# A change to a kernel

A Trainium2 kernel in Tile for eight cores. Each change is traced through the code before it is run; then its result is given, and at the end why.

## The inputs

From the reference program:

~~~python
D_MODEL = 1024
BATCH = 1
SEQ = 1024
DEPTH = 1
PLE_DIM = 256
CONV_DIM = D_MODEL
CONV_K = 3
RET_HEADS = 8
RET_DK = D_MODEL // 16
RET_DV = 2 * RET_DK
QK_W = RET_HEADS * RET_DK
V_W = RET_HEADS * RET_DV
RET_CHUNK = 128
ROPE_BASE = 10000.0
N_GROUPS = 4
EXPERTS_PER_GROUP = 8
N_EXPERTS = N_GROUPS * EXPERTS_PER_GROUP
TOP_K_IN_GROUP = 2
D_EXPERT = D_MODEL // 2
MOE_BLOCK = 128
EPS = 1e-6
W_IN_WIDTHS = (CONV_DIM, CONV_DIM, CONV_DIM, QK_W, QK_W, V_W, V_W, D_MODEL, D_MODEL)
W_IN_TOTAL = sum(W_IN_WIDTHS)
kernel_name = 'hybrid_conv_retention_hmoe'
_drawn_inputs = setup_float32
def setup_float32(seed: int = 0) -> dict:
    key = jax.random.key(0)
    ks = jax.random.split(key, 24)
    f32 = jnp.float32
    def nrm(k, shape, scale):
        return jax.random.normal(k, shape, f32) * scale
    def gain(k, shape):
        return 1.0 + 0.02 * jax.random.normal(k, shape, f32)
    L = DEPTH
    return {
        'x': nrm(ks[0], (BATCH, SEQ, D_MODEL), 1.0),
        'p': nrm(ks[1], (DEPTH, BATCH, SEQ, PLE_DIM), 1.0),
        'g_mix': gain(ks[2], (L, D_MODEL)),
        'w_in': nrm(ks[3], (L, D_MODEL, W_IN_TOTAL), D_MODEL ** -0.5),
        'conv_w': nrm(ks[4], (L, CONV_K, CONV_DIM), CONV_K ** -0.5),
        'g_ret': gain(ks[5], (L, V_W)),
        'w_out_conv': nrm(ks[6], (L, CONV_DIM, D_MODEL), CONV_DIM ** -0.5),
        'w_out_ret': nrm(ks[7], (L, V_W, D_MODEL), V_W ** -0.5),
        'w_o': nrm(ks[8], (L, D_MODEL, D_MODEL), D_MODEL ** -0.5),
        'g_moe': gain(ks[9], (L, D_MODEL)),
        'w_rg': nrm(ks[10], (L, D_MODEL, N_GROUPS), D_MODEL ** -0.5),
        'b_rg': nrm(ks[11], (L, N_GROUPS), 0.01),
        'w_re': nrm(ks[12], (L, D_MODEL, N_EXPERTS), D_MODEL ** -0.5),
        'b_re': nrm(ks[13], (L, N_EXPERTS), 0.01),
        'w_exp_gate': nrm(ks[14], (L, N_EXPERTS, D_MODEL, D_EXPERT), D_MODEL ** -0.5),
        'w_exp_up': nrm(ks[15], (L, N_EXPERTS, D_MODEL, D_EXPERT), D_MODEL ** -0.5),
        'w_exp_down': nrm(ks[16], (L, N_EXPERTS, D_EXPERT, D_MODEL), D_EXPERT ** -0.5),
        'g_ple_in': gain(ks[17], (L, D_MODEL)),
        'w_ple_gate': nrm(ks[18], (L, D_MODEL, D_MODEL), D_MODEL ** -0.5),
        'w_ple_proj': nrm(ks[19], (L, PLE_DIM, D_MODEL), PLE_DIM ** -0.5),
        'g_ple_post': gain(ks[20], (L, D_MODEL)),
        'g_final': gain(ks[21], (D_MODEL,)),
    }
def setup_float32(seed=0):
    import zlib
    import numpy as np
    out = dict(_drawn_inputs(seed))
    spreads = {}
    factors = {'g_ret': 4.861,
     'b_rg': 19.622,
     'b_re': 12.433,
     'g_ple_in': 22.902,
     'g_ple_post': 23.034,
     'g_final': 7.538,
     'g_moe': 3.354}
    for name, (base, spread) in spreads.items():
        noise = np.random.default_rng([zlib.crc32(name.encode()), seed]).standard_normal(out[name].shape)
        drawn = base * np.exp(spread * noise) if base else spread * noise
        out[name] = __import__('jax').numpy.asarray(drawn.astype(out[name].dtype))
    for name, factor in factors.items():
        out[name] = (out[name] * factor).astype(out[name].dtype)
    return out
def setup_inputs():
    return {k: jnp.asarray(v).astype(jnp.bfloat16) for k, v in setup_float32(0).items()}
~~~

## The kernel

This version passes the check below. Parts that the changes do not touch are left out, as marked.

~~~python
from contextlib import ExitStack
# ... lines 2 to 7 stand in the diff
BF = mybir.dt.bfloat16
F16 = mybir.dt.float16
F32 = mybir.dt.float32
# ... lines 11 to 17 stand in the diff
    return {
        "x": (None, ALL, None),
        "p": (None, None, ALL, None),
        "conv_w": (None, None, ALL),
        "g_ret": (None, ALL),
# ... lines 23 to 26 left out
def _tables():
    inv = (np.float32(10000.0) ** (-np.arange(0, 64, 2, dtype=np.float32) / np.float32(64))).astype(np.float32)
    ang = np.arange(1024, dtype=np.float32)[:, None] * inv[None, :]
    rope = np.stack([np.cos(ang).T, np.sin(ang).T], axis=1)
    rope = np.ascontiguousarray(np.concatenate([rope, rope]))
# ... lines 32 to 45 left out
    ident = np.eye(128, dtype=np.float16)
    upper = (i[:, None] < i[None, :]).astype(np.float16)
    iota = np.broadcast_to(np.arange(1, C + 1, dtype=np.float16), (128, C))
    c16 = np.ascontiguousarray(np.concatenate([ident, upper, iota], axis=1))
    return rope, rot, head, c16
def kernel(tc, ins, outs):
# ... lines 52 to 57 left out
    pid = nc.sync.partition_id()
    order = tc.manual_schedule(engines={mybir.EngineType.PE, mybir.EngineType.Activation, mybir.EngineType.DVE, mybir.EngineType.SP, mybir.EngineType.Pool})
    SYNC = mybir.DependencyInfo(mybir.DependencyClass.Sync, mybir.DependencyReason.DATA)
    def after(inst, earlier):
        tc.add_manual_dep(inst.ins, earlier.ins.name, SYNC, reason="load held back for an exchange")
    with ExitStack() as st:
        st.enter_context(order)
        pers = st.enter_context(tc.sbuf_pool(name="pers", bufs=1))
# ... lines 66 to 69 left out
        s1p = s1.__enter__()
        def bank(dt=F32, n=512):
            return psp.tile([128, n], dt, tag="ps", name="ps")
        def halves():
            return [(hf, slice(hf * 512, (hf + 1) * 512)) for hf in range(2)]
        def c4(ap):
            return ap.rearrange("p (c t) -> p c t", c=4)
        def flat(ap):
            return ap.rearrange("p c t -> p (c t)")
        x_sb = pers.tile([128, 1024], BF, name="x_sb")
        nc.sync.dma_start(out=x_sb[:], in_=ins["x"][0])
        c16 = pers.tile([128, 256 + C], F16, name="c16")
# ... lines 82 to 109 stand in the diff
        ones_bf = pers.tile([128, 128], BF, name="ones_bf")
        nc.vector.memset(ones_bf[:], 1.0)
        junk = pers.tile([128, 1024], BF, name="junk")
        cu = s1p.tile([128, 1026], F16, name="cu")
        nc.vector.memset(cu[:, 0:2], 0.0)
        def sumsq(src, nm):
            a = pers.tile([128, 2], F32, name="ss_" + nm)
            nc.scalar.activation(junk[:, 0:512], src[:, 0:512], AF.Square, accum_out=a[:, 0:1])
            nc.vector.scalar_tensor_tensor(junk[:, 512:1024], src[:, 512:1024], 1.0, src[:, 512:1024], op0=ALU.mult, op1=ALU.mult, accum_out=a[:, 1:2])
            return a
        def rstd(a, n, nm):
            r = pers.tile([128, 1], F32, name="r_" + nm)
            nc.vector.tensor_tensor(r[:], a[:, 0:1], a[:, 1:2], op=ALU.add)
            nc.scalar.activation(r[:], r[:], AF.Sqrt, bias=eps[:], scale=1.0 / n)
            nc.vector.reciprocal(r[:], r[:])
            return r
# ... lines 126 to 131 stand in the diff
        nc.vector.scalar_tensor_tensor(dg[:, 1, :], ident, r0[:], dg[:, 0, :], op0=ALU.mult, op1=ALU.subtract)
        idb = pers.tile([128, 128], BF, name="idb")
# ... lines 134 to 145 stand in the diff
            pt = bank()
            for i in range(2):
                k = 2 * j + i
                for lo in range(2):
# ... lines 150 to 156 stand in the diff
                inc = cc.remote_dma_broadcast_einops(hT[:, :, s, :], hTs[:, s, :], remote_sem=cc.sems[j], repeat="R p k t -> S p R k t")
                cc.wait_inc(cc.sems[j], inc, acquire=[hT[:, :, s, :]])
        nc.gpsimd.tensor_copy(rope[64:128], rope[0:64])
        after(load_w("v"), last_h)
        rot = s1p.tile([128, 128], F16, name="rot")
        nc.sync.dma_start(out=rot[:], in_=rot_d[:, :])
        load_w("c")
        hc = s1p.tile([128, 258], F32, name="hc")
        nc.sync.dma_start(out=hc[:], in_=head_d[bass.ds(pid, 1)].rearrange("o p f -> p (o f)"))
# ... lines 166 to 168 left out
        load_w("mr")
        bulk = []
        def big(dst, src, gate=None):
            d = nc.sync.dma_start(out=dst, in_=src)
            if len(bulk) >= 2:
                after(d, bulk[-2])
            if gate is not None:
                after(d, gate)
            bulk.append(d)
# ... lines 178 to 185 stand in the diff
        w_o = load_big(ins["w_o"][0], "big2", "w_o")
        w_r = pers.tile([128, 8, 36], BF, name="w_r")
# ... lines 188 to 203 stand in the diff
                    nc.tensor.matmul(c4(pss[hf][:]), lhsT=wt[n][:, k, :], rhs=hT[:, 4 * hf:4 * hf + 4, k, :], start=k == 0, stop=k == 7)
        def fmajor(n):
            pss = [bank(), bank()]
            fmajor_k(n, pss, range(8))
            return pss
        def a2a(src, nm):
            dst = s3p.tile([128, 8, 128], F16, name=nm)
            with tc.collective(replica_groups=G8, shared_outs=[dst[:]], sems=1) as cc:
# ... lines 212 to 228 stand in the diff
            fmajor_k("u", ps_u, (2 * j, 2 * j + 1))
        qk16 = s1p.tile([128, 1024], F16, tag="qk16", name="qk16")
        qkc = s1p.tile([128, 1024], F32, tag="qkc", name="qkc")
        for hf, sl in halves():
            nc.scalar.copy(qk16[:, sl], ps_qk[hf][:])
            nc.vector.tensor_tensor(qkc[:, sl], ps_qk[hf][:], rope[:, 0, sl], op=ALU.mult)
        u16 = s1p.tile([128, 1024], F16, tag="u16", name="u16")
        for hf, sl in halves():
            nc.scalar.copy(u16[:, sl], ps_u[hf][:])
        qkr = s1p.tile([64, 2, 1024], F16, name="qkr")
        rtmp = s1p.tile([128, 1024], F32, tag="rtmp", name="rtmp")
# ... lines 240 to 247 left out
        for hf, sl in halves():
            pr = bank()
# ... lines 250 to 259 left out
        for hf, sl in halves():
# ... lines 261 to 267 left out
        for hf in range(2):
            psc = bank()
            for c in range(4):
                sl = slice((4 * hf + c) * 128, (4 * hf + c + 1) * 128)
                nc.tensor.matmul(psc[:, c * 128:(c + 1) * 128], lhsT=qkr[:, 1, sl], rhs=qkr[:, 0, sl], start=True, stop=True)
            nc.vector.tensor_tensor(sm[:, 4 * hf:4 * hf + 4, :], c4(psc[:]), hc[:, 0:128].unsqueeze(1).to_broadcast([128, 4, 128]), op=ALU.mult)
        ps_b = fmajor("b")
        acc = s1p.tile([128, 1024], F16, tag="u16", name="acc")
        nc.vector.tensor_scalar(acc[:], cu[:, 2:1026], cols[:, 11:12], None, op0=ALU.mult)
        nc.vector.scalar_tensor_tensor(acc[:], cu[:, 1:1025], cols[:, 10:11], acc[:], op0=ALU.mult, op1=ALU.add)
        nc.vector.scalar_tensor_tensor(acc[:], cu[:, 0:1024], cols[:, 9:10], acc[:], op0=ALU.mult, op1=ALU.add)
        z = s1p.tile([128, 8, 128], F16, tag="z", name="z")
# ... lines 280 to 285 stand in the diff
        for c in range(7):
            nc.tensor.matmul(kvs[c // 4][0:64, (c % 4) * 128:(c % 4 + 1) * 128], lhsT=kd[:, c, :], rhs=v_tok[:, c, :], start=True, stop=True)
        nc.vector.tensor_copy(sts[:, 1, :], kvs[0][0:64, 0:128])
        for c in range(1, 7):
            nc.vector.scalar_tensor_tensor(sts[:, c + 1, :], sts[:, c, :], hc[0:64, 257:258],
                                           kvs[c // 4][0:64, (c % 4) * 128:(c % 4 + 1) * 128], op0=ALU.mult, op1=ALU.add)
        nc.vector.tensor_copy(st16[:, 1:8, :], sts[:, 1:8, :])
        ps = fmajor("sg")
        silu = s1p.tile([128, 1024], F32, tag="qkc", name="silu")
        for hf, sl in halves():
# ... lines 296 to 299 left out
        for hf in range(2):
            po = bank()
            pos_.append(po)
            for c in range(4):
                cc_ = 4 * hf + c
                sl = slice(c * 128, (c + 1) * 128)
                nc.tensor.matmul(po[:, sl], lhsT=sm[:, cc_, :], rhs=v_tok[:, cc_, :], start=True, stop=cc_ == 0)
                if cc_ > 0:
                    nc.tensor.matmul(po[:, sl], lhsT=qd[:, cc_, :], rhs=st16[:, cc_, :], start=False, stop=True)
        for hf in range(2):
            sq = s1p.tile([128, 512], F32, name="sq", bufs=2)
            nc.scalar.activation(sq[:], pos_[hf][:], AF.Square)
# ... lines 312 to 317 stand in the diff
        pt = bank(F16, 1024)
        for hf, sl in halves():
            nc.vector.tensor_tensor(on[:, 4 * hf:4 * hf + 4, :], c4(pos_[hf][:]), ss[:, 4 * hf:4 * hf + 4].unsqueeze(2).to_broadcast([128, 4, 128]), op=ALU.mult)
            for c in range(4 * hf, 4 * hf + 4):
                nc.tensor.transpose(pt[:, c * 128:(c + 1) * 128], on[:, c, :], ident)
            nc.vector.scalar_tensor_tensor(flat(rT[:, 4 * hf:4 * hf + 4, :]), pt[:, sl], gret32, silu[:, sl], op0=ALU.mult, op1=ALU.mult)
        rA = a2a(rT, "rA")
        gates = {}
        gates_src = {n: s1p.tile([128, 8, 128], F16, tag=t_, name="t" + n) for n, t_ in (("mc", "u16"), ("mr", "z"))}
# ... lines 327 to 337 stand in the diff
                pj = bank()
                for f in range(4):
                    ft = 4 * hf + f
                    for k in range(8):
                        nc.tensor.matmul(pj[:, f * 128:(f + 1) * 128], lhsT=w[:, k, ft * 128:(ft + 1) * 128], rhs=src[:, k, :], start=k == 0, stop=k == 7)
# ... lines 343 to 345 left out
        def use_conv(hf, pj):
            s = slice(4 * hf, 4 * hf + 4)
# ... lines 348 to 351 left out
            nc.vector.scalar_tensor_tensor(flat(mb[:]), flat(gates["mr"][:, s, :]), 1.0, pj[:], op0=ALU.add, op1=ALU.mult)
            nc.vector.tensor_tensor(mix[:, s, :], ma[:, s, :], mb[:], op=ALU.add)
        proj_T(w_oc, zA, use_conv)
        pss = [bank(), bank()]
        for hf, sl in halves():
            nc.tensor.matmul(pss[hf][:], lhsT=id2[:], rhs=x_sb[:, sl], start=True, stop=False)
        proj_T(w_or, rA, use_ret)
        for ks in (range(0, 4), range(4, 8)):
            for hf, sl in halves():
                for k in ks:
                    nc.tensor.matmul(pss[hf][:], lhsT=mix[:, k, :], rhs=w_o[:, k, sl], start=False, stop=k == 7)
        x1 = pers.tile([128, 1024], F32, name="x1")
        xg = pers.tile([128, 1024], F16, name="xg")
        a1 = pers.tile([128, 2], F32, name="ss_x1")
        hmT = pers.tile([128, 8, 128], F16, name="hmT")
        ptr = [bank(F16, 512), bank(F16, 512)]
        for hf, sl in halves():
            nc.vector.scalar_tensor_tensor(xg[:, sl], pss[hf][:], 0.03125, gb["g_moe"][:, sl], op0=ALU.mult, op1=ALU.mult)
# ... lines 370 to 404 stand in the diff
        gmax, sg_, se_, rden, cmax = (sm1[:, i:i + 1] for i in range(5))
        nc.vector.reduce_max(gmax, lg[:, 0:4], axis=AX)
        gm = pers.tile([128, 4], F32, name="gm")
        nc.vector.tensor_scalar(gm[:], lg[:, 0:4], gmax, -1e30, op0=ALU.is_lt, op1=ALU.mult)
        lem = pers.tile([128, 32], F32, name="lem")
        nc.vector.tensor_tensor(lem[:].rearrange("p (g e) -> p g e", g=4), lg[:, 4:36].rearrange("p (g e) -> p g e", g=4),
                                gm[:].unsqueeze(2).to_broadcast([128, 4, 8]), op=ALU.add)
        top = pers.tile([128, 8], F32, name="top")
        nc.vector.max(top[:], lem[:])
        mask = pers.tile([128, 32], F16, name="mask")
        nc.vector.tensor_scalar(mask[:], lem[:], top[:, 1:2], None, op0=ALU.is_ge)
# ... lines 416 to 453 stand in the diff
        nc.scalar.activation(lec[:], lec[:], AF.Exp)
        nc.scalar.preload_act_table(AF.Silu)
        em = pers.tile([128, 32], F32, name="em")
        nc.vector.scalar_tensor_tensor(em[:], lem[:], top[:, 1:2], lec[:], op0=ALU.is_ge, op1=ALU.mult, accum_out=se_)
        nc.vector.tensor_tensor(rden, sg_, se_, op=ALU.mult)
        nc.vector.reciprocal(rden, rden)
        W = pers.tile([128, 32], F16, name="W")
        nc.vector.tensor_scalar(W[:], em[:], rden, None, op0=ALU.mult)
# ... lines 462 to 469 stand in the diff
        pT = moe.tile([128, 2, 128], BF, name="pT")
        pp = bank(BF, 1024)
# ... lines 472 to 596 stand in the diff
            nc.vector.tensor_tensor(x2[:, sl], x2[:, sl], gb["g_final"][:, sl], op=ALU.mult)
        r3 = rstd(a3, 1024, "fin")
# ... lines 599 to 608 stand in the diff
~~~

## The check

Each version is built for the chip and then run in the instruction-level simulator with its race detector on. The run must end, and the outputs must be finite and agree with the reference within bounds. A version can fail by a data race, a semaphore race, a deadlock, NaN or inf, wrong values, a read of memory that it has not written, or a refusal by the build. The simulator fills memory that was never written with NaN and refuses most reads of bytes that still belong to an earlier tile. Tile gives a tile its slot at its first write; tiles of one tag take their slots in the order in which the code first writes them, while other ready work may be reordered; a deadlock over slots is found when the kernel is built.

## Change 1, to the kernel above

~~~diff
--- before.py
+++ after.py
@@ -2,6 +2,8 @@
 import numpy as np
 import concourse.bass as bass
 from concourse import mybir
+from concourse.kernels.custom_comms.operand import DstId, remote_transfer
+from concourse.libnrt import PhysicalAddress, get_dma_mask_from_physical, logical_to_physical_core_id
 AF = mybir.ActivationFunctionType
 ALU = mybir.AluOpType
 AX = mybir.AxisListType.X
@@ -11,7 +13,7 @@
 ALL = ("core_a", "core_b", "hbm")
 G8 = [list(range(8))]
 EPS = 1e-6
-C = 24
+C = 20
 C0, C1 = 16, C - 16
 NE = 4
 def input_shard_spec():
@@ -82,28 +84,30 @@
         nc.scalar.dma_start(out=c16[:], in_=c16_d[:, :])
         nc.scalar.preload_act_table(AF.Sqrt)
         ident, upper, iota = c16[:, 0:128], c16[:, 128:256], c16[:, 256:256 + C]
-        rows = s1p.tile([12, 128], BF, name="rows")
+        rows = s1p.tile([20, 128], BF, name="rows")
         nc.scalar.dma_start(out=rows[0:8, :], in_=ins["g_mix"][0].rearrange("(k p) -> k p", p=128))
         nc.gpsimd.dma_start(out=rows[8:9, :], in_=ins["g_ret"][:, :])
         nc.gpsimd.dma_start(out=rows[9:12, :], in_=ins["conv_w"][0])
-        grow = s1p.tile([4, 1024], BF, name="grow")
-        GN = ("g_moe", "g_ple_in", "g_ple_post", "g_final")
+        nc.gpsimd.dma_start(out=rows[12:20, :], in_=ins["g_ple_in"][0].rearrange("(k p) -> k p", p=128))
+        grow = pers.tile([3, 1024], BF, name="grow")
+        GN = ("g_moe", "g_ple_post", "g_final")
         b_r = s1p.tile([1, 36], BF, name="b_r")
         for j, n in enumerate(GN):
-            nc.gpsimd.dma_start(out=grow[j:j + 1, :], in_=ins[n][:, :] if j < 3 else ins[n][:].unsqueeze(0))
+            nc.gpsimd.dma_start(out=grow[j:j + 1, :], in_=ins[n][:, :] if j < 2 else ins[n][:].unsqueeze(0))
         nc.gpsimd.dma_start(out=b_r[:, 0:4], in_=ins["b_rg"][:, :])
         nc.gpsimd.dma_start(out=b_r[:, 4:36], in_=ins["b_re"][:, :])
         win = ins["w_in"][0].rearrange("(k p) n -> p k n", p=128)
         offs = dict(u=0, c=1024, b=2048, q=3072, k=3584, v=4096, sg=5120, mc=6144, mr=7168)
         wt = {}
         def load_w(n):
-            wt[n] = s1p.tile([128, 8, 128], BF, name="w_" + n)
-            return nc.sync.dma_start(out=wt[n][:], in_=win[:, :, bass.ds(pid * 128 + offs[n], 128)])
-        wt["qk"] = s1p.tile([128, 8, 128], BF, name="w_qk")
+            wt[n] = w4[:, len(wt)] if len(wt) < 4 else s1p.tile([128, 8, 128], BF, name="w_" + n)[:]
+            return nc.sync.dma_start(out=wt[n], in_=win[:, :, bass.ds(pid * 128 + offs[n], 128)])
+        w4 = pers.tile([128, 4, 8, 128], BF, tag="wg2", name="w4")
+        wt["qk"] = w4[:, 0]
         nc.sync.dma_start(out=wt["qk"][:, :, 0:64], in_=win[:, :, bass.ds(pid * 64 + offs["q"], 64)])
         nc.sync.dma_start(out=wt["qk"][:, :, 64:128], in_=win[:, :, bass.ds(pid * 64 + offs["k"], 64)])
         load_w("u")
-        rope = s1p.tile([128, 2, 1024], F32, name="rope")
+        rope = pers.tile([128, 2, 1024], F32, tag="wg1", name="rope")
         nc.sync.dma_start(out=rope[0:64], in_=rope_d[:, :, :])
         eps = pers.tile([128, 1], F32, name="eps")
         nc.vector.memset(eps[:], EPS)
@@ -126,6 +130,10 @@
         warm = bank()
         for _ in range(50):
             nc.tensor.matmul(warm[:, 0:128], lhsT=ones_bf[:], rhs=ones_bf[:], start=True, stop=True)
+        def keep_warm(n):
+            pw_ = bank()
+            for _ in range(n):
+                nc.tensor.matmul(pw_[:, 0:128], lhsT=ones_bf[:], rhs=ones_bf[:], start=True, stop=True)
         r0 = rstd(sumsq(x_sb, "h"), 1024, "h")
         dg = s1p.tile([128, 2, 128], BF, name="dg")
         nc.vector.tensor_scalar(dg[:, 0, :], ident, r0[:], None, op0=ALU.mult)
@@ -134,12 +142,12 @@
         nc.vector.tensor_copy(idb[:], ident)
         id2 = pers.tile([128, 128], BF, name="id2")
         nc.vector.tensor_scalar(id2[:], ident, 2.0, None, op0=ALU.mult)
-        sel = s1p.tile([4, 4, 128], BF, name="sel")
-        nc.vector.tensor_copy(sel[:], c16[0:4, 0:4].unsqueeze(2).to_broadcast([4, 4, 128]))
+        sel = pers.tile([3, 3, 128], BF, name="sel")
+        nc.vector.tensor_copy(sel[:], c16[0:3, 0:3].unsqueeze(2).to_broadcast([3, 3, 128]))
         pg = bank(BF, 1024)
-        nc.tensor.transpose(pg[:, 0:12], rows[:], idb[0:12, 0:12])
-        cols = s1p.tile([128, 12], F32, name="cols")
-        nc.vector.tensor_copy(cols[:], pg[:, 0:12])
+        nc.tensor.transpose(pg[:, 0:20], rows[:], idb[0:20, 0:20])
+        cols = pers.tile([128, 20], F32, name="cols")
+        nc.vector.tensor_copy(cols[:], pg[:, 0:20])
         gret32 = cols[:, 8:9]
         hTs = s1p.tile([128, 8, 128], F16, tag="z", name="hTs")
         for j in range(4):
@@ -150,7 +158,7 @@
                     nc.tensor.matmul(pt[:, i * 128:(i + 1) * 128], lhsT=x_sb[:, k * 128:(k + 1) * 128], rhs=dg[:, lo, :], start=lo == 0, stop=lo == 1)
             nc.vector.tensor_scalar(hTs[:, 2 * j, :], pt[:, 0:128], cols[:, 2 * j:2 * j + 1], None, op0=ALU.mult)
             last_h = nc.scalar.activation(hTs[:, 2 * j + 1, :], pt[:, 128:256], AF.Copy, scale=cols[:, 2 * j + 1:2 * j + 2])
-        hT = s1p.tile([128, 8, 8, 128], F16, name="hT")
+        hT = pers.tile([128, 8, 8, 128], F16, tag="E1", name="hT")
         with tc.collective(replica_groups=G8, shared_outs=[hT[:]], sems=4) as cc:
             for j in range(4):
                 s = slice(2 * j, 2 * j + 2)
@@ -178,8 +186,8 @@
         def load_big(src, tag, name, gate=None):
             t = pers.tile([128, 8, 1024], BF, tag=tag, name=name)
             v_ = src.rearrange("(k p) n -> p k n", p=128)
-            big(t[:, 0:4, :], v_[:, 0:4, :], gate)
-            big(t[:, 4:8, :], v_[:, 4:8, :], gate)
+            for k in range(0, 8, 2):
+                big(t[:, k:k + 2, :], v_[:, k:k + 2, :], gate)
             return t
         w_oc = load_big(ins["w_out_conv"][0], "big0", "w_oc")
         w_or = load_big(ins["w_out_ret"][0], "big1", "w_or")
@@ -188,16 +196,19 @@
         nc.sync.dma_start(out=w_r[:, :, 0:4], in_=ins["w_rg"][0].rearrange("(k p) n -> p k n", p=128), allow_slow_non_contiguous=True)
         nc.sync.dma_start(out=w_r[:, :, 4:36], in_=ins["w_re"][0].rearrange("(k p) n -> p k n", p=128))
         wg, wu, wd = {}, {}, {}
-        def exp_tiles(pool, e):
-            wg[e] = pool.tile([128, 8, 512], BF, name=f"wg{e}")
-            wu[e] = pool.tile([128, 8, 512], BF, name=f"wu{e}")
-            wd[e] = pool.tile([128, 4, 1024], BF, name=f"wd{e}")
+        def exp_tiles(pool, e, which="gud"):
+            for n, t in (("g", wg), ("u", wu), ("d", wd)):
+                if n in which:
+                    t[e] = pool.tile([128, 4, 1024] if n == "d" else [128, 8, 512], BF, tag=f"w{n}{e}", name=f"w{n}{e}")
         def load_exp(e, which="gud", gate=None):
             for n, t, key in (("g", wg, "w_exp_gate"), ("u", wu, "w_exp_up"), ("d", wd, "w_exp_down")):
                 if n in which:
-                    big(t[e][:], ins[key][0, e].rearrange("(k p) n -> p k n", p=128), gate)
+                    src = ins[key][0, e].rearrange("(k p) n -> p k n", p=128)
+                    h = (2, 4)[n != "d"]
+                    big(t[e][:, 0:h], src[:, 0:h], gate)
+                    big(t[e][:, h:2 * h], src[:, h:2 * h], gate)
         exp_tiles(pers, 0)
-        load_exp(0, "g")
+        load_exp(0)
         def fmajor_k(n, pss, ks):
             for k in ks:
                 for hf in range(2):
@@ -212,17 +223,16 @@
                 inc = cc.remote_dma_broadcast_einops(dst[:], src[:], remote_sem=cc.sems[0], rearrange="R P S F -> S P R F")
                 cc.wait_inc(cc.sems[0], inc, acquire=[dst[:]])
             return dst
+        for i in range(12):
+            nc.tensor.matmul(warm[:], lhsT=ones_bf[:], rhs=x_sb[:, 0:512], start=True, stop=True)
         gb = {}
-        for j, n in enumerate(GN):
+        def gain(j):
+            n = GN[j]
             gb[n] = pers.tile([128, 1024], BF, name="b_" + n)
             for hf, sl in halves():
                 pb = bank()
                 nc.tensor.matmul(pb[:], lhsT=sel[:, j, :], rhs=grow[:, sl], start=True, stop=True)
-                (nc.scalar.copy if hf else nc.vector.tensor_copy)(gb[n][:, sl], pb[:])
-        bb = pers.tile([128, 36], F32, name="bb")
-        pb = bank()
-        nc.tensor.matmul(pb[:, 0:36], lhsT=ones_bf[0:1, :], rhs=b_r[:], start=True, stop=True)
-        nc.vector.tensor_copy(bb[:], pb[:, 0:36])
+                nc.scalar.copy(gb[n][:, sl], pb[:])
         ps_qk, ps_u = [bank(), bank()], [bank(), bank()]
         for j in range(4):
             fmajor_k("qk", ps_qk, (2 * j, 2 * j + 1))
@@ -280,6 +290,11 @@
         for hf, sl in halves():
             nc.vector.tensor_tensor(z[:, 4 * hf:4 * hf + 4, :], c4(ps_b[hf][:]), c4(acc[:, sl]), op=ALU.mult)
         zA = a2a(z, "zA")
+        gain(0)
+        bb = pers.tile([128, 36], F32, name="bb")
+        pb = bank()
+        nc.tensor.matmul(pb[:, 0:36], lhsT=ones_bf[0:1, :], rhs=b_r[:], start=True, stop=True)
+        nc.scalar.copy(bb[:], pb[:, 0:36])
         sts = s1p.tile([64, 8, 128], F32, tag="rtmp", name="sts")
         st16 = s1p.tile([64, 8, 128], F16, name="st16")
         kvs = [bank(), bank()]
@@ -312,6 +327,8 @@
             nc.vector.reduce_sum(ss[:, 4 * hf:4 * hf + 4], c4(sq[:]), axis=AX)
         ps_mc = [bank(), bank()]
         fmajor_k("mc", ps_mc, range(8))
+        ps_mr = [bank(), bank()]
+        fmajor_k("mr", ps_mr, range(0, 4))
         nc.scalar.activation(ss[:], ss[:], AF.Sqrt, bias=eps[:], scale=1.0 / 128)
         nc.vector.reciprocal(ss[:], ss[:])
         on = s1p.tile([128, 8, 128], F16, tag="qk16", name="on")
@@ -327,11 +344,19 @@
         for hf in range(2):
             nc.scalar.activation(gates_src["mc"][:, 4 * hf:4 * hf + 4, :], c4(ps_mc[hf][:]), AF.Tanh, scale=0.5)
         gates["mc"] = a2a(gates_src["mc"], "Amc")
-        ps_mr = fmajor("mr")
+        fmajor_k("mr", ps_mr, range(4, 8))
         for hf in range(2):
             last_g = nc.scalar.activation(gates_src["mr"][:, 4 * hf:4 * hf + 4, :], c4(ps_mr[hf][:]), AF.Tanh, scale=0.5)
         gates["mr"] = a2a(gates_src["mr"], "Amr")
-        load_exp(0, "ud", last_g)
+        nc.scalar.preload_act_table(AF.Sqrt)
+        exp_tiles(pers, 1, "g")
+        exp_tiles(pers, 2, "g")
+        load_exp(1, "g")
+        load_exp(2, "g")
+        E1 = pers.tile([128, 8192], BF, tag="E1", name="E1")
+        wu[1] = E1[:, 0:4096].rearrange("p (k n) -> p k n", k=8)
+        wd[1] = E1[:, 4096:8192].rearrange("p (k n) -> p k n", k=4)
+        load_exp(1, "ud")
         s1.__exit__(None, None, None)
         def proj_T(w, src, consume):
             for hf in range(2):
@@ -370,35 +395,36 @@
             nc.scalar.activation(junk[:, sl], pss[hf][:], AF.Square, scale=0.5, accum_out=a1[:, hf:hf + 1])
             for k in range(4):
                 nc.tensor.transpose(ptr[hf][:, k * 128:(k + 1) * 128], xg[:, (4 * hf + k) * 128:(4 * hf + k + 1) * 128], ident)
-            if hf == 0:
-                nc.vector.tensor_copy(hmT[:, 0:4, :], c4(ptr[0][:]))
+        for hf in range(2):
+            nc.vector.tensor_copy(hmT[:, 4 * hf:4 * hf + 4, :], c4(ptr[hf][:]))
         r1 = pers.tile([128, 1], F32, name="r_moe")
         nc.vector.tensor_tensor(r1[:], a1[:, 0:1], a1[:, 1:2], op=ALU.add)
         nc.scalar.activation(r1[:], r1[:], AF.Sqrt, bias=eps[:], scale=1.0 / 1024)
-        nc.vector.tensor_copy(hmT[:, 4:8, :], c4(ptr[1][:]))
         nc.vector.reciprocal(r1[:], r1[:])
         nc.vector.tensor_scalar(r1[:], r1[:], 16.0, None, op0=ALU.mult)
-        hm = pers.tile([128, 1024], F16, name="hm")
-        for hf, sl in halves():
-            nc.scalar.activation(hm[:, sl], xg[:, sl], AF.Copy, scale=r1[:])
-        for hf, sl in halves():
-            nc.scalar.activation(x1[:, sl], pss[hf][:], AF.Copy, scale=0.5)
         s3.__exit__(None, None, None)
         moe = st.enter_context(tc.sbuf_pool(name="moe", bufs=1, reuse_waits="tile"))
+        hm = moe.tile([128, 1024], F16, name="hm")
+        x1h = moe.tile([128, 1024], F16, name="x1h")
+        for hf, sl in halves():
+            nc.scalar.activation(hm[:, sl], xg[:, sl], AF.Copy, scale=r1[:])
+        for hf, sl in halves():
+            nc.scalar.activation(x1[:, sl], pss[hf][:], AF.Copy, scale=0.5)
         XT0 = [moe.tile([128, 8, 8 * C0], F16, tag=f"XT0_{e}", name=f"XT0_{e}") for e in range(NE)]
-        XT1 = moe.tile([128, 8, NE * 8 * C1 + 8], F16, name="XT1")
+        XT1 = moe.tile([128, 8, 8 * NE * C1 + 8], F16, name="XT1")
         P0 = moe.tile([128, 32, C0], F16, name="P0")
         P1 = moe.tile([128, 32, C1], F16, name="P1")
-        for e in range(1, NE):
-            exp_tiles(moe, e)
         p_sb = moe.tile([128, 256], BF, name="p_sb")
         nc.sync.dma_start(out=p_sb[:], in_=ins["p"][0, 0])
         w_pp = moe.tile([128, 2, 1024], BF, tag="w_pp", name="w_pp")
         nc.sync.dma_start(out=w_pp[:], in_=ins["w_ple_proj"][0].rearrange("(k p) n -> p k n", p=128))
-        load_exp(1, "gud", last_g)
+        exp_tiles(moe, 2, "ud")
+        exp_tiles(moe, 3)
+        load_exp(2, "u")
         pl = bank()
         for k in range(8):
             nc.tensor.matmul(pl[:, 0:36], lhsT=hmT[:, k, :], rhs=w_r[:, k, :], start=k == 0, stop=k == 7)
+        keep_warm(20)
         lg = pers.tile([128, 36], F32, name="lg")
         nc.vector.scalar_tensor_tensor(lg[:], pl[:, 0:36], r1[:], bb[:], op0=ALU.mult, op1=ALU.add)
         sm1 = pers.tile([128, 16], F32, name="sm1")
@@ -416,38 +442,39 @@
         ppos = bank()
         nc.tensor.matmul(ppos[:, 0:32], lhsT=upper, rhs=mask[:], start=True, stop=True)
         nc.tensor.matmul(ppos[:, 32:64], lhsT=ones_bf[:], rhs=mask[:], start=True, stop=True)
+        keep_warm(10)
         pos1 = pers.tile([128, 32], F16, name="pos1")
         nc.vector.scalar_tensor_tensor(pos1[:], ppos[:, 0:32], 1.0, mask[:], op0=ALU.add, op1=ALU.mult)
         nc.vector.tensor_tensor(P0[:], iota[:, 0:C0].unsqueeze(1).to_broadcast([128, 32, C0]), pos1[:].unsqueeze(2).to_broadcast([128, 32, C0]), op=ALU.is_equal)
-        lgc = pers.tile([128, 4], F32, name="lgc")
-        lec = pers.tile([128, 32], F32, name="lec")
+        nc.vector.tensor_tensor(P1[:], iota[:, C0:C].unsqueeze(1).to_broadcast([128, 32, C1]), pos1[:].unsqueeze(2).to_broadcast([128, 32, C1]), op=ALU.is_equal)
         XS0 = pers.tile([128, 8, NE, 8, C0], F16, tag="big2", name="XS0")
-        XS1 = moe.tile([128, 8, NE * 8 * C1 + 8], F16, tag="XS1", name="XS1")
+        XS1 = moe.tile([128, 8, 8 * NE * C1 + 8], F16, tag="XS1", name="XS1")
         P0f, P1f = P0[:].rearrange("p e s -> p (e s)"), P1[:].rearrange("p e s -> p (e s)")
         for dt in range(8):
             pg = bank()
             nc.tensor.matmul(pg[:], lhsT=hm[:, dt * 128:(dt + 1) * 128], rhs=P0f, start=True, stop=True)
             (nc.vector.tensor_copy if dt % 2 else nc.scalar.copy)(XS0[:, :, :, dt, :], pg[:].rearrange("p (S e s) -> p S e s", S=8, e=NE))
-        nc.vector.tensor_tensor(P1[:], iota[:, C0:C].unsqueeze(1).to_broadcast([128, 32, C1]), pos1[:].unsqueeze(2).to_broadcast([128, 32, C1]), op=ALU.is_equal)
+        for j in range(2):
+            pg = bank()
+            for i in range(4):
+                dt = 4 * j + i
+                nc.tensor.matmul(pg[:, i * 128:(i + 1) * 128], lhsT=hm[:, dt * 128:(dt + 1) * 128], rhs=P1f, start=True, stop=True)
+            (nc.vector.tensor_copy if j % 2 else nc.scalar.copy)(
+                XS1[:, :, 64 * j:64 * j + 64].rearrange("p S (j f) -> p j S f", j=4), pg[:].rearrange("p (j S f) -> p j S f", j=4, S=8))
         nc.vector.reduce_max(cmax, ppos[:, 32:64], axis=AX)
-        nc.vector.tensor_copy(XS1[:, :, 256:260], ppos[:, 32:64].rearrange("p (S e) -> p S e", e=NE))
-        nc.vector.tensor_copy(XS1[:, :, 260:264], cmax.unsqueeze(2).to_broadcast([128, 8, 4]))
-        for j in range(4):
-            pg = bank()
-            for i in range(2):
-                dt = 2 * j + i
-                nc.tensor.matmul(pg[:, i * 256:(i + 1) * 256], lhsT=hm[:, dt * 128:(dt + 1) * 128], rhs=P1f, start=True, stop=True)
-            last_x = (nc.vector.tensor_copy if j % 2 else nc.scalar.copy)(
-                XS1[:, :, 64 * j:64 * j + 64].rearrange("p S (j f) -> p j S f", j=2), pg[:].rearrange("p (j S f) -> p j S f", j=2, S=8))
+        nc.vector.tensor_copy(XS1[:, :, 128:132], ppos[:, 32:64].rearrange("p (S e) -> p S e", e=NE))
+        last_x = nc.vector.tensor_copy(XS1[:, :, 132:136], cmax.unsqueeze(2).to_broadcast([128, 8, 4]))
         with tc.collective(replica_groups=G8, shared_outs=[t[:] for t in XT0 + [XT1]], sems=NE + 1) as cc:
             for e in range(NE):
                 inc = cc.remote_dma_broadcast_einops(XT0[e][:], XS0[:, :, e, :, :].rearrange("p S k s -> p S (k s)"), remote_sem=cc.sems[e], rearrange="R P S F -> S P R F")
                 cc.wait_inc(cc.sems[e], inc, acquire=[XT0[e][:]])
             inc = cc.remote_dma_broadcast_einops(XT1[:], XS1[:], remote_sem=cc.sems[NE], rearrange="R P S F -> S P R F")
             cc.wait_inc(cc.sems[NE], inc, acquire=[XT1[:]])
-        for e in range(2, NE):
-            load_exp(e, "gud", last_x)
+        load_exp(2, "d", last_x)
+        load_exp(3, "gud", last_x)
         w_pg = load_big(ins["w_ple_gate"][0], "big0", "w_pg", last_x)
+        lgc = pers.tile([128, 4], F32, name="lgc")
+        lec = pers.tile([128, 32], F32, name="lec")
         nc.vector.tensor_scalar(lgc[:], lg[:, 0:4], gmax, None, op0=ALU.subtract)
         nc.vector.tensor_scalar(lec[:], lem[:], top[:, 0:1], None, op0=ALU.subtract)
         nc.scalar.activation(lgc[:], lgc[:], AF.Exp, accum_out=sg_)
@@ -462,8 +489,7 @@
         PW0 = moe.tile([128, NE, 8, C0], F16, name="PW0")
         PW1 = moe.tile([128, NE, 8, C1], F16, name="PW1")
         W4 = W[:].rearrange("p (r e) -> p r e", e=NE)
-        PwT0 = moe.tile([128, NE, 128], F16, name="PwT0")
-        PwT1 = moe.tile([128, NE // 2, 128], F16, name="PwT1")
+        PwT = moe.tile([128, NE + 1, 128], F16, name="PwT")
         for PW, P_, n in ((PW0, P0, C0), (PW1, P1, C1)):
             for e in range(NE):
                 nc.vector.tensor_tensor(PW[:, e], P_[:].rearrange("p (r e) s -> p r e s", e=NE)[:, :, e, :], W4[:, :, e].unsqueeze(2).to_broadcast([128, 8, n]), op=ALU.mult)
@@ -472,125 +498,148 @@
         for k in range(2):
             nc.tensor.transpose(pp[:, k * 128:(k + 1) * 128], p_sb[:, k * 128:(k + 1) * 128], idb[:])
         nc.vector.tensor_copy(pT[:], pp[:, 0:256].rearrange("p (k t) -> p k t", k=2))
-        ple = moe.tile([128, 1024], F32, name="ple")
-        for hf, sl in halves():
-            pq = bank()
-            for k in range(2):
-                nc.tensor.matmul(pq[:], lhsT=pT[:, k, :], rhs=w_pp[:, k, sl], start=k == 0, stop=k == 1)
-            nc.scalar.copy(ple[:, sl], pq[:])
-        pw = bank(F16, 1024)
-        for e in range(NE):
-            nc.tensor.transpose(pw[:, e * 128:(e + 1) * 128], PW0[:, e].rearrange("p r s -> p (r s)"), ident)
-        for a in range(2):
-            nc.tensor.transpose(pw[:, (4 + a) * 128:(5 + a) * 128], PW1[:, 2 * a:2 * a + 2].rearrange("p e r s -> p (e r s)"), ident)
-        nc.vector.tensor_copy(PwT0[:], c4(pw[:, 0:512]))
-        nc.vector.tensor_copy(PwT1[:], pw[:, 512:768].rearrange("p (a t) -> p a t", a=2))
-        flf = pers.tile([1, 5], F32, name="flf")
-        nc.vector.reduce_max(flf[:], XT1[0:1, :, 256:261].rearrange("p R c -> p c R"), axis=AX)
+        gain(1)
+        gain(2)
+        flf = pers.tile([1, 6], F32, name="flf")
         fli = pers.tile([1, 8], mybir.dt.int32, name="fli")
-        nc.vector.tensor_copy(fli[:, 0:5], flf[:])
-        nc.vector.reduce_max(flf[:, 0:1], flf[:, 0:4], axis=AX)
-        nc.vector.tensor_copy(fli[:, 5:6], flf[:, 0:1])
-        yb = pers.tile([128, NE + 2, 1024], F16, tag="big2", name="yb")
-        y1 = moe.tile([128, 2, 1024], F16, tag="XS1", name="y1")
+        def counts():
+            nc.vector.reduce_max(flf[:, 0:5], XT1[0:1, :, 128:133].rearrange("p R c -> p c R"), axis=AX)
+            nc.vector.reduce_max(flf[:, 5:6], flf[:, 0:4], axis=AX)
+            nc.vector.tensor_copy(fli[:, 0:6], flf[:])
+        yb = pers.tile([128, NE + 1, 1024], F16, tag="big2", name="yb")
+        y1 = moe.tile([128, 1024], F16, tag="XS1", name="y1")
         nc.gpsimd.memset(y1[:], 0.0)
+        ENG = (mybir.EngineType.PE, mybir.EngineType.Activation, mybir.EngineType.DVE)
         hids = {}
-        def gate_up(e, rhs, n, hid, sils, banks):
-            pga, pup = banks
+        def main_gu(e):
+            hid = moe.tile([128, 4, 128], F16, name="hid", bufs=2)
+            hids[e] = hid
+            pga, pup = bank(), bank()
             for hp in range(2):
                 for (pt_, w) in ((pga, wg[e]), (pup, wu[e])):
                     for ht in (2 * hp, 2 * hp + 1):
                         for dt in range(8):
-                            nc.tensor.matmul(pt_[:, ht * n:(ht + 1) * n].rearrange("p (r s) -> p r s", r=8), lhsT=w[:, dt, ht * 128:(ht + 1) * 128], rhs=rhs(dt), start=dt == 0, stop=dt == 7)
-                cs = slice(2 * hp * n, 2 * hp * n + 2 * n)
-                sil = sils()
+                            nc.tensor.matmul(pt_[:, ht * 128:(ht + 1) * 128].rearrange("p (r s) -> p r s", r=8), lhsT=w[:, dt, ht * 128:(ht + 1) * 128], rhs=XT0[e][:, :, dt * C0:(dt + 1) * C0], start=dt == 0, stop=dt == 7)
+                cs = slice(hp * 256, hp * 256 + 256)
+                sil = moe.tile([128, 256], F16, name="sil", bufs=2)
                 nc.scalar.activation(sil[:], pga[:, cs], AF.Silu)
                 nc.vector.tensor_tensor(hid[:].rearrange("p h s -> p (h s)")[:, cs], sil[:], pup[:, cs], op=ALU.mult)
-            return hid
-        def down(e, hid, n, dst, banks):
-            for hf, sl in halves():
-                py = banks[hf]
+        def main_down(e, cc):
+            y0 = moe.tile([128, 1024], F16, tag=f"XT0_{e}", name="y0")
+            for hf, sl in halves():
+                py = bank()
                 for ht in range(4):
-                    nc.tensor.matmul(py[0:n, :], lhsT=hid[:, ht, :], rhs=wd[e][:, ht, sl], start=ht == 0, stop=ht == 3)
-                (nc.vector.tensor_copy if hf else nc.scalar.copy)(dst(sl), py[0:n, :])
+                    nc.tensor.matmul(py[:], lhsT=hids[e][:, ht, :], rhs=wd[e][:, ht, sl], start=ht == 0, stop=ht == 3)
+                (nc.vector.tensor_copy if hf else nc.scalar.copy)(y0[:, sl], py[:])
+            send(cc, e, yb[:, e, :], y0[:])
         def send(cc, i, dst, src):
             inc = cc.remote_dma_broadcast_einops(dst, src, remote_sem=cc.sems[i], rearrange="R (S s) d -> S (R s) d")
             cc.wait_inc(cc.sems[i], inc, acquire=[dst])
-        def main_gu(e):
-            hid = moe.tile([128, 4, 128], F16, name="hid", bufs=2)
-            hids[e] = gate_up(e, lambda dt: XT0[e][:, :, dt * C0:(dt + 1) * C0], 128, hid, lambda: moe.tile([128, 256], F16, name="sil", bufs=2), [bank(), bank()])
-        def main_down(e, cc):
-            y0 = moe.tile([128, 1024], F16, name="y0", bufs=2)
-            down(e, hids[e], 128, lambda sl: y0[:, sl], [bank(), bank()])
-            send(cc, e, yb[:, e, :], y0[:])
+        def extra(e, b4):
+            xc, hs, ht_, hT_ = xtr
+            nc.vector.tensor_copy(xc[:].rearrange("p k (R s) -> p k R s", s=C1), XT1[:, :, 0:128].rearrange("p R (k f) -> p k R f", k=8)[:, :, :, e * C1:(e + 1) * C1])
+            for pt_, w in ((b4[0], wg[e]), (b4[1], wu[e])):
+                for dt in range(8):
+                    nc.tensor.matmul(pt_[0:32, :], lhsT=xc[:, dt, :], rhs=w[:, dt, :], start=dt == 0, stop=dt == 7)
+            nc.scalar.activation(hs[:], b4[0][0:32, :], AF.Silu)
+            nc.vector.tensor_tensor(ht_[:], hs[:], b4[1][0:32, :], op=ALU.mult)
+            for h in range(4):
+                nc.tensor.transpose(bT[:, h * 32:(h + 1) * 32], ht_[:, h * 128:(h + 1) * 128], c16[0:32, 0:32])
+            nc.vector.tensor_copy(hT_[:].rearrange("p h t -> p (h t)"), bT[:, 0:128])
+            for hf, sl in halves():
+                for h in range(4):
+                    nc.tensor.matmul(b4[2 + hf][0:32, :], lhsT=hT_[:, h, :], rhs=wd[e][:, h, sl], start=h == 0, stop=h == 3)
+                (nc.vector.tensor_copy if hf else nc.scalar.copy)(y1[32 * e:32 * e + 32, sl], b4[2 + hf][0:32, :])
         comb = [bank(), bank()]
-        def combine(lhsT, i, start=False, stop=False):
-            for hf, sl in halves():
-                nc.tensor.matmul(comb[hf][:], lhsT=lhsT, rhs=yb[:, i, sl], start=start, stop=stop)
-        with tc.collective(replica_groups=G8, shared_outs=[yb[:]], sems=NE + 2) as cc:
+        def combine(i, start=False, stop=False):
+            for hf, sl in halves():
+                nc.tensor.matmul(comb[hf][:], lhsT=PwT[:, i, :], rhs=yb[:, i, sl], start=start, stop=stop)
+        ple = moe.tile([128, 1024], F32, name="ple")
+        with tc.collective(replica_groups=G8, shared_outs=[yb[:]], sems=NE + 1) as cc:
+            for hf, sl in halves():
+                pq = bank()
+                for k in range(2):
+                    nc.tensor.matmul(pq[:], lhsT=pT[:, k, :], rhs=w_pp[:, k, sl], start=k == 0, stop=k == 1)
+                nc.scalar.copy(ple[:, sl], pq[:])
             main_gu(0)
+            counts()
+            pw = bank(F16, 1024)
+            for e in range(NE):
+                nc.tensor.transpose(pw[:, e * 128:(e + 1) * 128], PW0[:, e].rearrange("p r s -> p (r s)"), ident)
+            nc.tensor.transpose(pw[:, 512:640], PW1[:].rearrange("p e r s -> p (e r s)"), ident)
+            nc.vector.tensor_copy(PwT[:], pw[:, 0:640].rearrange("p (a t) -> p a t", a=NE + 1))
+            sp_ = sumsq(ple, "ple")
+            for hf, sl in halves():
+                nc.vector.tensor_scalar(x1h[:, sl], x1[:, sl], 1.0 / 64, None, op0=ALU.mult)
+            id64 = moe.tile([128, 128], F16, name="id64")
+            nc.vector.tensor_scalar(id64[:], ident, 64.0, None, op0=ALU.mult)
             main_gu(1)
             main_down(0, cc)
             main_gu(2)
+            big_ = nc.values_load(fli[0:1, 5:6], engines=ENG, min_val=0, max_val=128)
+            ces = [nc.values_load(fli[0:1, e:e + 1], engines=ENG, min_val=0, max_val=128) for e in range(NE)]
             main_down(1, cc)
-            combine(PwT0[:, 0, :], 0, start=True)
-            ENG = (mybir.EngineType.PE, mybir.EngineType.Activation, mybir.EngineType.DVE)
-            big_ = nc.values_load(fli[0:1, 5:6], engines=ENG, min_val=0, max_val=128)
+            combine(0, start=True)
+            main_gu(3)
+            main_down(2, cc)
+            combine(1)
+            main_down(3, cc)
+            nc.scalar.preload_act_table(AF.Sqrt)
+            rp = rstd(sp_, 1024, "ple")
+            nc.vector.tensor_scalar(rp[:], rp[:], 0.5, None, op0=ALU.mult)
+            nc.vector.scalar_tensor_tensor(ple[:], ple[:], rp[:], gb["g_ple_post"][:], op0=ALU.mult, op1=ALU.mult)
+            combine(2)
+            combT = [bank(), bank()]
+            def combineT(i, start=False, stop=False):
+                for dt in range(8):
+                    nc.tensor.matmul(combT[dt // 4][:, dt % 4 * 128:(dt % 4 + 1) * 128], lhsT=x1h[:, dt * 128:(dt + 1) * 128] if i < 0 else yb[:, i, dt * 128:(dt + 1) * 128],
+                                     rhs=id64[:] if i < 0 else PwT[:, i, :], start=start, stop=stop)
             xb = [bank() for _ in range(4)]
-            hidx = moe.tile([128, 4, 64], F16, name="hidx")
-            silx = moe.tile([128, 128], F16, name="silx")
+            bT = xb[0][:].bitcast(F16)
+            xtr = (moe.tile([128, 8, 32], F16, name="xc"), moe.tile([32, 512], F16, name="hs"), moe.tile([32, 512], F16, name="ht"), moe.tile([128, 4, 32], F16, name="hT_"))
             with tc.If(big_ > C0):
                 for e in range(NE):
-                    ce = nc.values_load(fli[0:1, e:e + 1], engines=ENG, min_val=0, max_val=128)
-                    with tc.If(ce > C0):
-                        h1 = gate_up(e, lambda dt: XT1[:, :, dt * 32 + e * C1:dt * 32 + (e + 1) * C1], 64, hidx, lambda: silx, xb[0:2])
-                        down(e, h1, 64, lambda sl: y1[64 * (e % 2):64 * (e % 2) + 64, e // 2, sl], xb[2:4])
-            for a in range(2):
-                pr = slice(64 * a, 64 * a + 64)
-                inc = cc.remote_dma_broadcast_einops(yb[pr, NE:NE + 2, :], y1[pr], remote_sem=cc.sems[NE + a], rearrange="R (S s) a d -> S (R s) a d")
-                cc.wait_inc(cc.sems[NE + a], inc, acquire=[yb[pr, NE:NE + 2, :]])
-            main_gu(3)
-            main_down(2, cc)
-            combine(PwT0[:, 1, :], 1)
-            main_down(3, cc)
-            combine(PwT0[:, 2, :], 2)
-            combine(PwT1[:, 0, :], NE)
-            combine(PwT1[:, 1, :], NE + 1)
-        nc.scalar.preload_act_table(AF.Sqrt)
-        rp = rstd(sumsq(ple, "ple"), 1024, "ple")
-        nc.vector.tensor_scalar(rp[:], rp[:], 0.5, None, op0=ALU.mult)
-        nc.vector.scalar_tensor_tensor(ple[:], ple[:], rp[:], gb["g_ple_post"][:], op0=ALU.mult, op1=ALU.mult)
-        combine(PwT0[:, 3, :], 3, stop=True)
+                    with tc.If(ces[e] > C0):
+                        extra(e, xb)
+            send(cc, NE, yb[:, NE, :], y1[:])
+        for dt in range(8):
+            sl = slice(dt % 4 * 128, (dt % 4 + 1) * 128)
+            dsl = slice(dt * 128, (dt + 1) * 128)
+            nc.tensor.matmul(combT[dt // 4][:, sl], lhsT=x1h[:, dsl], rhs=id64[:], start=True, stop=False)
+            for i in range(3):
+                nc.tensor.matmul(combT[dt // 4][:, sl], lhsT=yb[:, i, dsl], rhs=PwT[:, i, :], start=False, stop=False)
+            for i in (3, 4):
+                nc.tensor.matmul(combT[dt // 4][:, sl], lhsT=yb[:, i, dsl], rhs=PwT[:, i, :], start=False, stop=i == 4)
+        combine(3)
+        combine(4, stop=True)
+        xqT = moe.tile([128, 8, 128], F16, tag="XT0_0", name="xqT")
+        gpi = pers.tile([128, 8], F32, name="gpi")
+        nc.vector.tensor_scalar(gpi[:], cols[:, 12:20], 1.0 / 64, None, op0=ALU.mult)
+        nc.vector.tensor_tensor(xqT[:, 0:4, :], c4(combT[0][:]), gpi[:, 0:4].unsqueeze(2).to_broadcast([128, 4, 128]), op=ALU.mult)
+        for k in range(4, 8):
+            nc.scalar.activation(xqT[:, k, :], combT[1][:, (k - 4) * 128:(k - 3) * 128], AF.Copy, scale=gpi[:, k:k + 1])
+        pss = [bank(), bank()]
+        for ks in (range(4), range(4, 8)):
+            for hf, sl in halves():
+                for k in ks:
+                    nc.tensor.matmul(pss[hf][:], lhsT=xqT[:, k, :], rhs=w_pg[:, k, sl], start=k == 0, stop=k == 7)
         x2 = x1
-        xq = moe.tile([128, 1024], F16, tag="XT0_0", name="xq")
-        xqT = moe.tile([128, 8, 128], F16, tag="XT0_1", name="xqT")
         a2 = pers.tile([128, 2], F32, name="ss_x2")
-        ptr = [bank(F16, 512), bank(F16, 512)]
         for hf, sl in halves():
             nc.vector.tensor_tensor(x2[:, sl], comb[hf][:], x1[:, sl], op=ALU.add)
-            nc.vector.scalar_tensor_tensor(xq[:, sl], x2[:, sl], 1.0 / 64, gb["g_ple_in"][:, sl], op0=ALU.mult, op1=ALU.mult)
-            for k in range(4):
-                nc.tensor.transpose(ptr[hf][:, k * 128:(k + 1) * 128], xq[:, (4 * hf + k) * 128:(4 * hf + k + 1) * 128], ident)
             nc.scalar.activation(junk[:, sl], x2[:, sl], AF.Square, accum_out=a2[:, hf:hf + 1])
-            nc.vector.tensor_copy(xqT[:, 4 * hf:4 * hf + 4, :], c4(ptr[hf][:]))
         r2 = rstd(a2, 1024, "pin")
         nc.vector.tensor_scalar(r2[:], r2[:], 32.0, None, op0=ALU.mult)
         nc.scalar.preload_act_table(AF.Tanh)
-        pss = [bank(), bank()]
-        for k in range(4):
-            for hf, sl in halves():
-                nc.tensor.matmul(pss[hf][:], lhsT=xqT[:, k, :], rhs=w_pg[:, k, sl], start=k == 0, stop=False)
-        for hf, sl in halves():
-            for k in range(4, 8):
-                nc.tensor.matmul(pss[hf][:], lhsT=xqT[:, k, :], rhs=w_pg[:, k, sl], start=False, stop=k == 7)
+        nc.vector.tensor_tensor(x2[:], x2[:], ple[:], op=ALU.add)
         th = moe.tile([128, 1024], F32, tag="w_pp", name="th")
-        ob = moe.tile([128, 1024], BF, tag="XT0_2", name="ob")
+        ob = moe.tile([128, 1024], BF, tag="XT0_1", name="ob")
         a3 = pers.tile([128, 2], F32, name="ss_x3")
         for hf, sl in halves():
             nc.scalar.activation(th[:, sl], pss[hf][:], AF.Tanh, scale=r2[:])
         nc.scalar.preload_act_table(AF.Sqrt)
         for hf, sl in halves():
-            nc.vector.scalar_tensor_tensor(th[:, sl], th[:, sl], 1.0, ple[:, sl], op0=ALU.add, op1=ALU.mult)
+            nc.vector.tensor_tensor(th[:, sl], th[:, sl], ple[:, sl], op=ALU.mult)
             nc.vector.tensor_tensor(x2[:, sl], x2[:, sl], th[:, sl], op=ALU.add)
             nc.scalar.activation(junk[:, sl], x2[:, sl], AF.Square, accum_out=a3[:, hf:hf + 1])
         for hf, sl in halves():
@@ -599,10 +648,18 @@
         nc.scalar.activation(ob[:, 0:512], x2[:, 0:512], AF.Copy, scale=r3[:])
         nc.vector.tensor_scalar(ob[:, 512:1024], x2[:, 512:1024], r3[:], None, op0=ALU.mult)
         oall = pers.tile([128, 8, 1024], BF, tag="big2", name="oall")
-        with tc.collective(replica_groups=G8, shared_outs=[oall[:]], sems=2) as cc:
-            for hf, sl in halves():
-                inc = cc.remote_dma_broadcast_einops(oall[:, :, sl], ob[:, sl], remote_sem=cc.sems[hf], repeat="R p f -> S p R f")
-                cc.wait_inc(cc.sems[hf], inc, acquire=[oall[:, :, sl]])
+        with tc.collective(replica_groups=G8, shared_outs=[oall[:]], sems=1) as cc:
+            for arm in tc.SwitchCoreId([mybir.EngineType.Pool], n=256):
+                rank = arm.logical % 8
+                first = arm.logical - rank
+                def phys(r):
+                    return logical_to_physical_core_id(first + r, arm.node_id_4, trn_type="TRN2")
+                masks = [get_dma_mask_from_physical(phys(r), phys(0)) for r in range(8)]
+                to = PhysicalAddress.from_phys(phys(0))
+                cc.remote_dma_fused([remote_transfer(dst_ids=[DstId(rid=to.rid, pnc=to.pnc)], dma_engine_mask=masks[rank], remote_sem=cc.sems[0].sem,
+                                                     src=ob[:], dst=oall[:, rank, :])])
+                if rank == 0:
+                    cc.wait_inc(cc.sems[0], sum(m.bit_count() for m in masks), acquire=[oall[:]])
         ov = outs[0][0].rearrange("(r p) f -> p r f", p=128)
-        for hf, sl in halves():
-            nc.sync.dma_start(out=ov[:, :, sl], in_=oall[:, :, sl])
+        for j in range(4):
+            nc.sync.dma_start(out=ov[:, 2 * j:2 * j + 2, :], in_=oall[:, 2 * j:2 * j + 2, :])
~~~

### Trace

1. Hunks in order.
 - Imports are added. `C` goes 24→20, so `C1`=4 and `iota` has 20 columns.
 - `rows` [20,128] takes `g_ple_in`; `grow` and `sel` shrink to 3 and move to `pers`.
 - Weights: `w4` holds four slices under tag `wg2`, `rope` takes `wg1`, `hT` takes `E1`.
 - `keep_warm` is added; `cols` becomes [128,20]; bulk loads are split; expert 0 is loaded whole early.
 - `gain(j)` is called late; `mr` is split in two; `E1` is reused for `wu[1]`, `wd[1]`.
 - Routing: `hm`, `x1h` go in `moe`; `XS1`/`XT1` rows become 136 wide; `PwT` is [128,5,128].
 - Overflow: `extra` replaces the narrow `gate_up`; `y1` is [128,1024]; a single `send` carries it; `yb` has 5 slots.
 - `combT` builds x2 transposed; the output gather goes to rank 0 only.

2. Do the `wt` slices collide? `wt["qk"]=w4[:,0]`, then u→1, v→2, c→3. At `load_w("mr")` the length is 4, so it takes an `s1p` tile. `wg2` is refilled by `load_exp(2,"g")`, written after all uses of those four. `rope`→`wg1` and `hT`→`E1` follow the same shape: 8 KiB for 8 KiB, 16 KiB for 16 KiB per partition. Tile's tracked releases order the loads behind the readers, and none of those readers depends on the new loads. Closed.

3. Does each moved name have a writer? `rows` gets 8+1+3+8=20 partitions; the transpose uses `idb[0:20,0:20]`, and `cols[:,12:20]` is `g_ple_in` by k. `gain` indexes `GN` 0..2 and `sel` has 3 selectors. `gb["g_ple_in"]` is no longer read. `gain(1)`, `gain(2)` precede the uses of `g_ple_post` and `g_final`. Closed.

4. Do the overflow send buffers index correctly? `P1f` has 32·4=128 columns, ordered S(8), e(4), s(4). Each `pg` takes four dt blocks, 512 columns, one bank. `XS1[:, :, 64j:64j+64]` splits as j=4, f=16; dt=0 lands at 0..15 and dt=7 at 112..127. Counts sit at 128..131 and `cmax` at 132..135. `counts()` reads 128:133 and writes `flf[:,0:5]`, then index 5 as the maximum of the first four; all six are converted. `XT1` is acquired before. Closed.

5. Does PSUM fit around the If? `comb` takes two banks at `combine(0)`, `xb` four, and `combT` is first written after the If: 2+4+2=8. The later `pss` pair reuses banks that the finished `xb` gives back. `bT` is a view of `xb[0]`; gate data there is read by Silu before the transposes, with the dependency tracked through the tile. The transposes have unit step and even counts, the form the Trainium skill's PSUM page gives as landing correctly. Closed.

6. Do the `combT` groups clear each other? For each dt all six matmuls finish before the next dt issues `start=True` in the same bank. The skill's PSUM page says the first flag clears bits, not data, so finished sums stay. Scaling: x1/64 times 64 gives x1, and `gpi` restores 1/64, matching the removed `xq`. The tail adds `ple` to x2 after its square sum, then adds `th*ple`, which equals (1+th)·ple. Closed.

7. Are `y0` in tag `XT0_e` and `hid` safe? Order is gu0, gu1, down0, gu2, down1, gu3, down2, down3. `y0` for e is first written after gu(e) reads `XT0[e]`; two `hid` slots suffice. Closed.

8. Which partition holds an overflow row? `xc` columns are `(R s)` with `s=C1=4`, R the token's core. The result goes to `y1[32 * e:32 * e + 32, sl]`, so the partition is 32e+4R+s. The receiver weights it with `PW1[:].rearrange("p e r s -> p (e r s)")`, row 32e+4r+s, r the expert's core.

9. Does the transport preserve that? `send(cc, NE, yb[:, NE, :], y1[:])` uses `"R (S s) d -> S (R s) d"`: 128=8·16, so partitions 16S..16S+15 go to core S, landing at 16R..16R+15. That suits `y0`, whose rows are 16r+s. For `y1`:
 - First: e=0, token core 0, s=0 is partition 0, sent to core 0, stored at 16R. The weight row there is 4R. They agree only for R=0.
 - Middle: e=1, token core 3 is partition 32+12=44, sent to core 44//16=2, not 3.
 - Last: e=3, token core 7 is partition 124, sent to core 7, stored at 16R+12+s, against weight row 96+4R+s; for R=0 that is 12 against 96.
 The removed code sent each 64-partition half separately, with 8 rows per destination and the expert parity outside, which kept the order. The new single send does not. So rows past slot 16 mostly reach the wrong core or row, and the weight meets a zero or a foreign row.

10. Is that path taken on these inputs? Each core has 128 tokens; an expert gets about 128·2/32=8 of them, spread near 2.7. Over 8·32=256 counts the expected number above 16 is around 0.6, so one or a few are likely but not certain. Above 20 is about a hundredth, so the smaller `C` is rarely felt. Where no count exceeds 16, `PW1` and `y1` are zero and step 9 is harmless. Where one does, that token mostly loses an expert's weighted output, a sizeable finite error in one row.

11. Does the gather leave unwritten reads? Every rank transfers `ob` to rank 0's `oall[:, rank, :]`; only rank 0 has `cc.wait_inc`. Yet every rank runs the store from `oall`. On ranks 1 to 7 those bytes held `yb` and no transfer writes them. Whether those ranks' outputs are compared, and whether the shared-output declaration counts as a claim, stands in no printed line; this stays open. The sum of mask bits for rank 0's wait matches one increment per engine and transfer, on the face of the code.

12. Weighing: memory reuse, PSUM and the transposed combine close. The gather's store on other ranks is a risk of a stale read, undecided. The firm fault is the layout mismatch of steps 8 and 9: it mostly shows when an expert takes more than 16 tokens of one core, and yields finite wrong rows. The forecast is wrong values, with a large chance that the data or the bounds let it through.

Verdict before the run: it gives wrong values (chance of passing: 45 in 100).

### Result

The version read memory that it had not written, or went out of bounds.

~~~text
concourse.bass_interp.WorkerFailure: Worker process crashed during simulation: 3 (exit code 1), 7 (exit code 1)
Worker 3 raised RuntimeError: Attempt to read data for sbuf tensor oall_1775 (id: 150) accessed memory that's potentially conflicting with
- yb_1054 (line 509, id: 116)
(The other workers' errors are in this exception's `raised`, and on stderr.)
~~~

## Trying a fix

Step 11: worker 3 stores `oall_1775` (id 150), which only rank 0 receives and acquires; its slot still holds `yb_1054` (id 116). Every storing rank needs the gathered data, because no printed line exempts its output. Separately, steps 8 and 9: overflow rows need one send per expert.

~~~diff
--- before.py
+++ after.py
@@ -556,5 +556,5 @@
                 nc.tensor.matmul(comb[hf][:], lhsT=PwT[:, i, :], rhs=yb[:, i, sl], start=start, stop=stop)
         ple = moe.tile([128, 1024], F32, name="ple")
-        with tc.collective(replica_groups=G8, shared_outs=[yb[:]], sems=NE + 1) as cc:
+        with tc.collective(replica_groups=G8, shared_outs=[yb[:]], sems=2 * NE) as cc:
             for hf, sl in halves():
                 pq = bank()
@@ -602,5 +602,6 @@
                     with tc.If(ces[e] > C0):
                         extra(e, xb)
-            send(cc, NE, yb[:, NE, :], y1[:])
+            for e in range(NE):
+                send(cc, NE + e, yb[32 * e:32 * e + 32, NE, :], y1[32 * e:32 * e + 32, :])
         for dt in range(8):
             sl = slice(dt % 4 * 128, (dt % 4 + 1) * 128)
@@ -650,15 +651,6 @@
         oall = pers.tile([128, 8, 1024], BF, tag="big2", name="oall")
         with tc.collective(replica_groups=G8, shared_outs=[oall[:]], sems=1) as cc:
-            for arm in tc.SwitchCoreId([mybir.EngineType.Pool], n=256):
-                rank = arm.logical % 8
-                first = arm.logical - rank
-                def phys(r):
-                    return logical_to_physical_core_id(first + r, arm.node_id_4, trn_type="TRN2")
-                masks = [get_dma_mask_from_physical(phys(r), phys(0)) for r in range(8)]
-                to = PhysicalAddress.from_phys(phys(0))
-                cc.remote_dma_fused([remote_transfer(dst_ids=[DstId(rid=to.rid, pnc=to.pnc)], dma_engine_mask=masks[rank], remote_sem=cc.sems[0].sem,
-                                                     src=ob[:], dst=oall[:, rank, :])])
-                if rank == 0:
-                    cc.wait_inc(cc.sems[0], sum(m.bit_count() for m in masks), acquire=[oall[:]])
+            inc = cc.remote_dma_broadcast_einops(oall[:], ob[:], remote_sem=cc.sems[0], repeat="R p f -> S p R f")
+            cc.wait_inc(cc.sems[0], inc, acquire=[oall[:]])
         ov = outs[0][0].rearrange("(r p) f -> p r f", p=128)
         for j in range(4):
~~~

Each rank now receives all eight slices and its four stores wait for the acquired `oall`. The overflow sends carry four rows per peer: partition 32e+4S+s reaches core S at 32e+4R+s, the row that `PwT` weights. The new risks are the three extra semaphores, the small sends, and a race or value error that the early stop hid. The old kernel used both forms, so passing is more likely than not. Chance of passing: 77 in 100.

The patched version passed the check.

The run confirms that an acquired `oall` on every storing core ends the refusal; the patched version was not run on a chip. It cures the fault and gives up the gather to rank 0 alone. Storing on rank 0 alone is another place, if the other outputs do not count. The `y1` hunk was not tested alone; "need one send per expert" is too strong, since the removed code carried two experts in each send, with `e // 2` in the free dimension. Reordering the `PW1` rows alone would not serve, since rows such as partition 44 of step 9 reach the wrong core.

## Why change 1 failed

Most reads need an earlier write into that tile in the same core's memory, by that core or by a peer. `cc.wait_inc` as called here executes nothing and moves no data, and the stores after the join wait for a count that the join pads up on ranks 1 to 7, so that wait is met with nothing received. Before the change the broadcast filled `oall` on every core, each with its own acquire.

On a chip the seven cores would send leftover bytes to `outs[0]`: `yb` fills slices 0 to 4 of `oall`, and slices 5 to 7 lie beyond it and were last held by `w_o`. Whether that spoils the result depends on whether those outputs are separate from rank 0's and are used, which no printed line shows, so harm is unclear; not run.

The trace in hindsight. Step 11 found the exact fault, then left it open by asking whether those outputs are compared and whether the shared-output declaration counts as a claim. The first was beside the point: the check itself refuses this read of bytes that belong to an earlier tile, whoever compares the output. The message answered the second. With the tag `big2` on both tiles and the ungated store, no schedule and no input could avoid the refusal. Step 12 then ranked it below the layout fault, whose trigger step 10 called only likely. Its forecast of wrong values is not what the run reported. Step 11's "those bytes held `yb`" is true of the first five slices only, since `yb` has five and `oall` eight of the same size.

Steps 8 and 9 name a layout mismatch in `send(cc, NE, yb[:, NE, :], y1[:])`, and step 9's "partition 44, sent to core 44//16=2, not 3" is sound arithmetic on the printed patterns. The failing run stopped before any output was compared, and the patched version changed the send together with the gather. So no printed run shows whether the mismatch would have failed the check, or whether any count exceeded `C0`.

Step 10's estimate was never computed from the inputs.

Step 2's "At `load_w("mr")` the length is 4" is unsupported: lines 166 to 168 just before that call are left out, and the loads of `b`, `sg` and `mc` stand in no printed line. Its conclusion holds, since any length of 4 or more gives `mr` an `s1p` tile.

To carry over. When a gather is narrowed from all cores to one, check every later read of the destination tile on the cores that no longer receive it, above all when the tile's tag held another tile before.
